# A change to a kernel

A Trainium2 kernel in raw Bass. Each change is traced through the code before it is run; then its result is given, and at the end why.

## The inputs

From the reference program:

~~~python
D_MODEL = 1024
BATCH = 1
SEQ = 512
DEPTH = 2
DEC_BATCH = 8
DEC_SEQ = 8
PAST_LEN = 4096
PAGE_SIZE = 128
N_MIXERS = 2
N_A_LAYERS = (DEPTH + 1) // 2
N_B_LAYERS = DEPTH // 2
HEAD_SIZE = 64
RWKV_HEADS = D_MODEL // HEAD_SIZE
DECAY_LORA = 64
AAA_LORA = 64
GATE_LORA = 128
GN_EPS = 6.4e-4
CONV_WIDTH = 31
LN_EPS = 1e-5
N_KEYS = 128
N_EXPERTS = N_KEYS * N_KEYS
PEER_HEADS = 8
PEER_TOPK = 16
PEER_DQ = 256
PEER_DK_HALF = PEER_DQ // 2
PEER_BLOCK = 128
RMS_EPS = 1e-6
kernel_name = "rwkv7_conformerconv_peer_hybrid_step"
_drawn_inputs = setup_inputs
def setup_inputs(seed: int = 0) -> dict:
    key = jax.random.key(seed)
    ks = iter(jax.random.split(key, 64))
    f32 = jnp.float32
    nrm = lambda shape, scale: jax.random.normal(next(ks), shape, f32) * scale
    D, A, Bn = D_MODEL, N_A_LAYERS, N_B_LAYERS
    H, N = RWKV_HEADS, HEAD_SIZE
    return {
        "x_prompt": nrm((BATCH, SEQ, D), 1.0),
        "x_sample": nrm((DEC_BATCH, DEC_SEQ, D), 1.0),
        "state_wkv": nrm((A, DEC_BATCH, H, N, N), 0.5),
        "state_shift": nrm((A, DEC_BATCH, D), 1.0),
        "state_conv": nrm((Bn, DEC_BATCH, CONV_WIDTH - 1, D), 0.5),
        "rwkv_mu": jax.random.uniform(next(ks), (A, 6, D), f32),
        "rwkv_w_rkv": nrm((A, 3, D, D), D ** -0.5),
        "rwkv_w0": nrm((A, D), 0.5) - 1.0,
        "rwkv_w1": nrm((A, D, DECAY_LORA), D ** -0.5),
        "rwkv_w2": nrm((A, DECAY_LORA, D), 0.5 * DECAY_LORA ** -0.5),
        "rwkv_a0": nrm((A, D), 0.1),
        "rwkv_a1": nrm((A, D, AAA_LORA), D ** -0.5),
        "rwkv_a2": nrm((A, AAA_LORA, D), 0.5 * AAA_LORA ** -0.5),
        "rwkv_g1": nrm((A, D, GATE_LORA), D ** -0.5),
        "rwkv_g2": nrm((A, GATE_LORA, D), GATE_LORA ** -0.5),
        "rwkv_k_k": 0.85 + nrm((A, D), 0.05),
        "rwkv_k_a": 1.0 + nrm((A, D), 0.05),
        "rwkv_r_k": nrm((A, H, N), 0.1),
        "rwkv_ln_w": 1.0 + nrm((A, D), 0.05),
        "rwkv_ln_b": nrm((A, D), 0.01),
        "rwkv_w_o": nrm((A, D, D), D ** -0.5),
        "conv_w_pw1": nrm((Bn, D, 2 * D), D ** -0.5),
        "conv_b_pw1": nrm((Bn, 2 * D), 0.01),
        "conv_w_dw": nrm((Bn, CONV_WIDTH, D), CONV_WIDTH ** -0.5),
        "conv_b_dw": nrm((Bn, D), 0.01),
        "conv_ln_g": 1.0 + nrm((Bn, D), 0.05),
        "conv_ln_b": nrm((Bn, D), 0.01),
        "conv_w_pw2": nrm((Bn, D, D), D ** -0.5),
        "conv_b_pw2": nrm((Bn, D), 0.01),
        "norm_mix": 1.0 + nrm((DEPTH, D), 0.05),
        "norm_ffn": 1.0 + nrm((DEPTH, D), 0.05),
        "peer_w_q": nrm((DEPTH, D, PEER_HEADS * PEER_DQ), D ** -0.5),
        "peer_sub_keys": nrm((DEPTH, PEER_HEADS, 2, N_KEYS, PEER_DK_HALF), PEER_DK_HALF ** -0.5),
        "peer_u": nrm((DEPTH, N_EXPERTS, D), D ** -0.5),
        "peer_v": nrm((DEPTH, N_EXPERTS, D), PEER_HEADS ** -0.5),
        "norm_final": 1.0 + nrm((D,), 0.05),
    }
def setup_inputs(seed=0):
    import zlib
    import numpy as np
    out = dict(_drawn_inputs(seed))
    spreads = {}
    factors = {'rwkv_ln_b': 2.774,
     'conv_b_pw1': 4.516,
     'conv_b_dw': 3.308,
     'conv_ln_b': 4.989,
     'conv_b_pw2': 3.636}
    for name, (base, spread) in spreads.items():
        noise = np.random.default_rng([zlib.crc32(name.encode()), seed]).standard_normal(out[name].shape)
        drawn = base * np.exp(spread * noise) if base else spread * noise
        out[name] = __import__('jax').numpy.asarray(drawn.astype(out[name].dtype))
    for name, factor in factors.items():
        out[name] = (out[name] * factor).astype(out[name].dtype)
    return out
~~~

## The kernel

This version passes the check below. Parts that the changes do not touch are left out, as marked.

~~~python
import concourse.bass as bass
from concourse import mybir
from contextlib import ExitStack
import numpy as np
F32 = mybir.dt.float32
U32 = mybir.dt.uint32
ALU = mybir.AluOpType
ACT = mybir.ActivationFunctionType
AX = mybir.AxisListType
P = 128
D = 1024
C = D // P
T = 512
SB, ST = 8, 8
NS = SB * ST
N = T + NS
HALF = N // 2
NB = T // P
HD = 64
TAPS = 31
PAST = TAPS - 1
HEADS, TOPK, NKEYS = 8, 16, 128
# ... lines 23 to 30 left out
NPAR = TAP0 + TAPS
class Steps:
    def __init__(self, sem, names, start=0, a_pass_ahead=False):
        self.sem, self.names, self.next = sem, list(names), 0
        self.start = len(self.names) if a_pass_ahead else start
    def value(self, name, i=0):
        return i * len(self.names) + (self.start + self.names.index(name) + 1)
    def all_before(self, i):
        return i * len(self.names) + self.start
    def before(self, name, i):
        assert self.start == len(self.names)
        return i * len(self.names) + (self.names.index(name) + 1)
    def begin(self, engine):
        assert self.start and self.next == 0
        engine.sem_inc(self.sem, self.start)
    def at(self, name):
        assert self.names[self.next] == name, (name, self.names[self.next])
        self.next = (self.next + 1) % len(self.names)
        return self.sem
class Region:
    def __init__(self, tensor, at=0):
        self.tensor, self.at = tensor, at
    def cut(self, *shape, parts=P, dtype=F32):
        n = int(np.prod(shape))
        view = self.tensor[0:parts, self.at:self.at + n]
        self.at += n
        assert self.at <= self.tensor.shape[1], (self.at, self.tensor.shape)
        if dtype != F32:
            view = view.bitcast(dtype)
        if len(shape) == 2:
            view = view.rearrange("p (a b) -> p a b", b=shape[1])
        if len(shape) == 3:
            view = view.rearrange("p (a b c) -> p a b c", b=shape[1], c=shape[2])
        return view
def halves(view):
    return view.rearrange("p (a b) -> p a b", b=HALF)
def of_banks(psum, bank, parts=slice(0, P)):
# ... lines 68 to 70 left out
def rmsnorm(nc, K, gain, out, store=None, ahead=()):
    n = K.name()
    x_in, constants = K.x_in, K.constants
    act_s = Steps(K.sem(f"{n}_act"), [f"square{c}" for c in range(C)] + ["root"])
    pe_s = Steps(K.sem(f"{n}_pe"), [f"summed{c}" for c in range(C)])
    dve_s = Steps(K.sem(f"{n}_dve"), [f"scaled{c}" for c in range(C)])
# ... lines 77 to 79 left out
    with nc.Block() as block:
        @block.scalar
        def _(act):
# ... lines 83 to 89 left out
            act.activation(halves(root), of_banks(K.ps, 0), ACT.Sqrt,
                                      bias=K.eps[:, 0:1], scale=1.0 / D).then_inc(act_s.at("root"), 1)
# ... lines 92 to 101 left out
        def _(dve):
# ... lines 103 to 106 left out
            for c in range(C):
                dve.scalar_tensor_tensor(out=out[:, c, :], in0=K.x[:, c, :],
                                                    scalar=K.par[:, gain, c:c + 1], in1=inv,
                                                    op0=ALU.mult, op1=ALU.mult).then_inc(dve_s.at(f"scaled{c}"), 1)
        @block.sync
        def _(sp):
            for buffer, source, loaded in ahead:
                sp.dma_start(buffer, source).then_inc(loaded, 16)
            if store is not None:
                for c in range(C):
                    sp.wait_ge(dve_s.sem, dve_s.value(f"scaled{c}"))
# ... lines 118 to 120 left out
    K.x_in, K.constants, K.level_in = [K.sem(f"x_in{j}") for j in range(C // 2)], K.sem("constants_loaded"), K.sem("level_in")
# ... lines 122 to 132 left out
def wkv(nc, K, I, normed, low_in, xm, y_out, hid_wa, hid_g, R, xm_at, wo_done, x_back, low2, prm, low_loaded, prm_loaded, wl):
# ... lines 134 to 138 left out
    at, rt, bt, kt = (factors[:, j, :] for j in range(4))
# ... lines 140 to 155 left out
    assert Q0.at <= dead_at + 3 * N
# ... lines 157 to 160 left out
    g_s = in_turn([Q3.cut(N) for _ in range(2)], Z.cut(N))
    bon = in_turn([Q3.cut(N) for _ in range(2)], Z.cut(N))
    y_s = Q3.cut(T)
    sc_state, s_tmp = [Q3.cut(P) for _ in range(2)], Q3.cut(P)
    r_tok, u_tok = Q3.cut(P), Q3.cut(P)
    yc, ysq = ([one] * (C - 1) + [Z.cut(T)] for one in (Q3.cut(T), Q3.cut(T)))
# ... lines 167 to 181 stand in the diff
        names = [f"{x}.0" for x in front.split()]
        for i in range(C):
            for x in steps:
                n = i + x.startswith("+") - x.startswith("-")
                if 0 <= n < C:
                    names.append(f"{x.lstrip('+-')}.{n}")
        return names + [f"{x[1:]}.{C - 1}" for x in steps if x.startswith("-")]
    pe_s = Steps(K.sem("wkv_pe"), passes("wa0 wa1 n1 n0 g",
                 ["bonus"] + [f"gram_{x}{e}" for x in ("L", "LT", "G", "RB", "RK") for e in range(2)]
                 + [x for l in range(1, LEVELS) for x in (f"y{l}_0", f"y{l}_1",
                                                         {1: "tok_v", 2: "tok_b", 3: "tok_k", LEVELS - 1: "+k0"}.get(l),
                                                         f"dXT{l}_0", f"dXT{l}_1") if x]
                 + "R0 +wa0 +wa1 U0 Y0 S0 R1 +k1 U1 Y1 S1 +r0 R2 U2 Y2 S2 +r1 +n1 +n0 R3 U3 +v0 Y3 S3 mean +v1 +g var".split()))
    act_s = Steps(K.sem("wkv_act"), passes("k0 k1 w0 a0 w1 a1 r0 r1 n1 n0 exps v0 v1 g",
                  ["gram_L0", "gram_L1"]
                  + [x for l in range(1, LEVELS) for x in (f"y{l}_0", f"y{l}_1",
                                                          {1: "tok_v", 2: "tok_b", 3: "tok_k"}.get(l)) if x]
                  + "+k0 R0 +w0 +a0 +w1 +a1 U0 R1 U1 +k1 +exps +r0 R2 U2 +r1 +n1 +n0 R3 U3 +v0 Y +v1 ysq +g sd".split()))
    dve_s = Steps(K.sem("wkv_dve"), passes("logs kf kk rk factors",
# ... lines 201 to 205 left out
    pool_s = Steps(K.sem("wkv_pool"), passes("", ["s_factors", "s_copies"]
                   + [f"co{l}_{e}" for l in range(1, LEVELS - 1) for e in range(2)] + ["XT_sides"]))
    assert NB == 4 and SLEVELS == 3
    ps = K.ps
    Y_AT, D_AT = P, 2 * P
    lev = lambda l, t: K.level[:, 2 * l + t, :]
    of_head = lambda e: slice(HD * e, HD * e + HD)
    of_half = lambda h: slice(h * HALF, (h + 1) * HALF)
# ... lines 214 to 227 left out
        tt, n = dve.tensor_tensor, (at.stop - at.start) // 4
# ... lines 229 to 252 left out
    with nc.Block() as block:
        @block.sync
        def _(sp):
# ... lines 256 to 258 left out
            for i in range(C):
                if i < C - 1:
                    for j, name in enumerate(("k1", "r1", "v1")):
                        if i:
                            sp.wait_ge(pe_s.sem, pe_s.value(f"{name}.{i}"))
                        else:
                            sp.wait_ge(mix_pe.sem, mix_pe.value(("key", "receptance", "value")[j]))
# ... lines 266 to 281 left out
            for j, t in enumerate((slice(0, T // 2), slice(T // 2, N))):
# ... lines 283 to 286 left out
        def _(pe):
            def project(n, src, j, h, name, bank):
                for k in range(C):
                    last = pe.matmul(ps[:, bank, 0:HALF], K.w[j][:, k, :], src[:, k, of_half(h)], start=k == 0, stop=k == C - 1)
# ... lines 291 to 293 left out
            def norm_sums(n, h):
                pe.matmul(ps[:, N_BANK[h] if n else 2 + h, 0:HALF], K.headones, sq[:, of_half(h)], start=True, stop=True).then_inc(pe_s.at(f"n{h}.{n}"), 1)
            def decay_and_rate(n, h):
                w_bank, a_bank = WA_BANK[h] if n else (2, 3)
                pe.matmul(ps[:, w_bank, 0:HALF], low2[0:HD, 0, :], hid_wa[0:HD, of_half(h)], start=True, stop=True)
                pe.matmul(ps[:, a_bank, 0:HALF], low2[HD:P, 0, :], hid_wa[HD:P, of_half(h)], start=True,
                          stop=True).then_inc(pe_s.at(f"wa{h}.{n}"), 1)
            def mixed(name, w, src, bank, k):
                pe.wait_ge(mix_dve.sem, mix_dve.value(f"{name}{k}"))
                for s in range(2):
                    last = pe.matmul(ps[:, bank + s, 0:HALF], w[:, k, :], src[:, k, of_half(s)], start=k == 0, stop=k == C - 1)
                if k == C - 1:
# ... lines 306 to 320 stand in the diff
                pe.wait_ge(low_loaded, 16)
                pe.wait_ge(mix_act.sem, mix_act.value("rate"))
                decay_and_rate(0, 0)
                for k in range(3, 6):
                    mixed("receptance", K.w[1], xm[0], 6, k)
                pe.wait_ge(act_s.sem, act_s.value("a0.0"))
                decay_and_rate(0, 1)
                for k in range(6, C):
                    mixed("receptance", K.w[1], xm[0], 6, k)
# ... lines 330 to 334 left out
                for k in range(C):
                    mixed("gate", low[:, :, P:2 * P], normed, 4, k)
                pe.wait_ge(mix_act.sem, mix_act.value("gate"))
# ... lines 338 to 362 left out
            def small_gram(i, name, left, right, bank, tiles):
                for b in range(NB):
                    for j, left_half, right_half, at_col in tiles:
                        for e in range(2):
                            col = slice(at_col + b * HD, at_col + (b + 1) * HD)
# ... lines 368 to 537 left out
        def _(act):
            def decay_and_rate(n, h):
                act.wait_ge(pe_s.sem, pe_s.value(f"wa{h}.{n}"))
                w_bank, a_bank = WA_BANK[h] if n else (2, 3)
                act.activation(sg[:, of_half(h)], ps[:, w_bank, 0:HALF], ACT.Sigmoid, bias=prm[:, W0:W0 + 1]).then_inc(act_s.at(f"w{h}.{n}"), 1)
                act.activation(av[:, of_half(h)], ps[:, a_bank, 0:HALF], ACT.Sigmoid, bias=prm[:, A0:A0 + 1]).then_inc(act_s.at(f"a{h}.{n}"), 1)
            def key(n, h):
                if n:
                    act.wait_ge(pe_s.sem, pe_s.value(f"k{h}.{n}"))
                else:
                    act.wait_ge(mix_pe.sem, mix_pe.value("key"))
                got = ps[:, K_BANK[h] if n else 4 + h, 0:HALF]
                act.activation(k_s[:, of_half(h)], got, ACT.Copy)
                act.activation(sq[:, of_half(h)], got, ACT.Square, scale=prm[:, K_K:K_K + 1]).then_inc(act_s.at(f"k{h}.{n}"), 1)
            def receptance(n, h):
                if n:
                    act.wait_ge(pe_s.sem, pe_s.value(f"r{h}.{n}"))
                else:
                    act.wait_ge(mix_pe.sem, mix_pe.value("receptance"))
                act.activation(r_s[:, of_half(h)], ps[:, R_BANK[h] if n else 6 + h, 0:HALF], ACT.Copy).then_inc(act_s.at(f"r{h}.{n}"), 1)
            def key_norm(n, h):
                act.wait_ge(pe_s.sem, pe_s.value(f"n{h}.{n}"))
                act.activation(nrm[:, of_half(h)], ps[:, N_BANK[h] if n else 2 + h, 0:HALF], ACT.Sqrt).then_inc(act_s.at(f"n{h}.{n}"), 1)
            def value(n, h):
                if n:
                    act.wait_ge(pe_s.sem, pe_s.value(f"v{h}.{n}"))
                    act.wait_ge(pool_s.sem, pool_s.value(f"s_copies.{n - 1}"))
                else:
                    act.wait_ge(mix_pe.sem, mix_pe.value("value"))
                act.activation(v_s[:, of_half(h)], ps[:, V_BANK[h] if n else h, 0:HALF], ACT.Copy).then_inc(act_s.at(f"v{h}.{n}"), 1)
            def exps(n, part):
                if part == 0:
                    act.wait_ge(dve_s.sem, dve_s.value(f"logs.{n}"))
                    act.activation(e_pos, cum, ACT.Exp, scale=-KAPPA)
                if part == 1:
                    act.activation(e_neg, cum, ACT.Exp, scale=KAPPA)
# ... lines 574 to 583 stand in the diff
            for j in range(2):
                key(0, j)
            for j in range(2):
                decay_and_rate(0, j)
            for j in range(2):
                receptance(0, j)
            key_norm(0, 1)
            key_norm(0, 0)
            for part in range(3):
                exps(0, part)
            for j in range(2):
                value(0, j)
            act.wait_ge(mix_pe.sem, mix_pe.value("gate"))
            act.activation(halves(hid_g), of_banks(ps, 4), ACT.Sigmoid).then_inc(mix_act.at("gate"), 1)
            def gate_terms(n):
                act.wait_ge(pe_s.sem, pe_s.value(f"g.{n}"))
                act.activation(halves(g_s[n]), of_banks(ps, 4), ACT.Copy).then_inc(act_s.at(f"g.{n}"), 1)
            def keep_sums(j):
                act.wait_ge(wo_summed, j + 1)
                act.activation(wo_part[:, 2 * j:2 * j + 2, :], in_two(ps[:, 4 + j, :]), ACT.Copy).then_inc(wo_kept, 1)
            gate_terms(0)
            for i in range(C):
                n, more = i + 1, i < C - 1
                for e, bank in enumerate((6, 7)):
                    act.wait_ge(pe_s.sem, pe_s.value(f"gram_L{e}.{i}"))
                    act.activation(L[:, e], by_block(ps[:, bank, 0:NB * HD]), ACT.Copy)
                    act.activation(L_low[HD:P, e], by_block(ps[HD:P, bank, NB * HD:2 * NB * HD]), ACT.Copy).then_inc(act_s.at(f"gram_L{e}.{i}"), 1)
                for l in range(1, LEVELS):
                    for g in range(2):
                        act.wait_ge(pe_s.sem, pe_s.value(f"y{l}_{g}.{i}"))
                        f = slice(0, P + HD if l < LEVELS - 1 else 2 * P)
                        act.activation(XY[g][:, :, f], ps[:, 4 * g:4 * g + 2, f], ACT.Copy).then_inc(act_s.at(f"y{l}_{g}.{i}"), 1)
                    if l <= 3:
                        j, bank, name = ((2, 6, "tok_v"), (0, 7, "tok_b"), (1, 6, "tok_k"))[l - 1]
                        act.wait_ge(pe_s.sem, pe_s.value(f"{name}.{i}"))
                        act.activation(ptok[:, j], by_block(ps[:, bank, :]), ACT.Copy).then_inc(act_s.at(f"{name}.{i}"), 1)
                def rows_R(b):
                    act.wait_ge(pe_s.sem, pe_s.value(f"R{b}.{i}"))
                    act.activation(r_tok, ps[:, 0, 0:P], ACT.Copy).then_inc(act_s.at(f"R{b}.{i}"), 1)
                def rows_U(b):
                    act.wait_ge(pe_s.sem, pe_s.value(f"U{b}.{i}"))
                    act.activation(u_tok, ps[:, 0, P:2 * P], ACT.Copy).then_inc(act_s.at(f"U{b}.{i}"), 1)
# ... lines 626 to 655 left out
                act.activation(y_s, ps[:, 1, :], ACT.Copy).then_inc(act_s.at(f"Y.{i}"), 1)
# ... lines 657 to 667 left out
                act.activation(in_two(sd[i]), ps[:, 0:2, 0:T // 2], ACT.Sqrt, bias=K.eps[:, 1:2], scale=1.0 / HD).then_inc(act_s.at(f"sd.{i}"), 1)
        @block.vector
        def _(dve):
            tt, ts, stt = dve.tensor_tensor, dve.tensor_scalar, dve.scalar_tensor_tensor
            def neighbours():
                dve.wait_ge(low_in, 32)
                hs, xs = (v[:, :, T:N].rearrange("p c (b t) -> p c b t", t=ST) for v in (normed, xx))
                tt(xx[:, :, 1:T], normed[:, :, 0:T - 1], normed[:, :, 1:T], ALU.subtract)
# ... lines 676 to 682 stand in the diff
            def logs(n):
                dve.wait_ge(prm_loaded, n * 16 + 16)
                dve.tensor_copy(ln[:, n % 2], prm[:, LN_W:LN_W + 2])
                dve.wait_ge(act_s.sem, act_s.value(f"w1.{n}"))
# ... lines 687 to 689 left out
                seqs = cum[:, T:N].rearrange("p (b t) -> p b t", t=ST)
                dve.tensor_copy(sc[:, 0:NB], blocks[:, :, P // 2 - 1])
                dve.tensor_copy(sc[:, NB:2 * NB], blocks[:, :, P - 1])
                dve.tensor_copy(sc[:, 3 * NB:3 * NB + SB], seqs[:, :, ST - 1])
                dve.drain()
                tt(sc[:, 2 * NB:3 * NB], sc[:, NB:2 * NB], sc[:, 0:NB], ALU.subtract)
                tt(blocks, blocks, unsq(sc[:, 0:NB], 2, P), ALU.subtract)
                dve.drain()
                tt(lprev, cum, sg, ALU.subtract).then_inc(dve_s.at(f"logs.{n}"), 1)
            def rated_key(n):
                dve.wait_ge(act_s.sem, act_s.value(f"{'k1' if n else 'a1'}.{n}"))
                ts(kf, av, 1.0, prm[:, K_A:K_A + 1], ALU.subtract, ALU.mult)
                dve.drain()
                stt(out=kf, in0=kf, scalar=1.0, in1=k_s, op0=ALU.add, op1=ALU.mult).then_inc(dve_s.at(f"kf.{n}"), 1)
            def reciprocal(view, part):
                w = view.shape[-1] // 4
                dve.reciprocal(view[:, part * w:(part + 1) * w], view[:, part * w:(part + 1) * w])
# ... lines 707 to 725 left out
                tt(bt, ba, e_neg, ALU.mult)
                dve.memset(sc_state[0], 0.0).then_inc(dve_s.at(f"factors.{n}"), 1)
            def last_norm(i):
# ... lines 729 to 738 stand in the diff
            for k in range(C):
                mix(2, xm[2][:, k, :], k).then_inc(mix_dve.at(f"value{k}"), 1)
            logs(0)
            rated_key(0)
            dve.wait_ge(rows_ready, 1)
            for k in range(C):
                mix(5, normed[:, k, :], k).then_inc(mix_dve.at(f"gate{k}"), 1)
            norm_floor(0)
            for part in range(4):
                reciprocal(nrm, part)
# ... lines 749 to 754 left out
            for i in range(C):
# ... lines 756 to 774 left out
                for l in range(1, LEVELS):
                    for g in range(2):
                        dve.wait_ge(pe_s.sem, pe_s.value(f"dXT{l}_{g}.{i}"))
                        if l < LEVELS - 1:
                            rows = later(XTd[:, :, 2 * g:2 * g + 2].rearrange("p e b f -> p e (b f)"), l)
                            tt(rows, rows, packed(ps[:, 4 * g:4 * g + 2, D_AT:D_AT + HD], l), ALU.add).then_inc(dve_s.at(f"XT{l}_{g}.{i}"), 1)
# ... lines 781 to 824 left out
        def _(pool):
            pool.memset(XT, 0.0).then_inc(zeroed, 1)
            pool.wait_ge(K.level_in, 16)
            for i in range(C):
                pool.wait_ge(dve_s.sem, dve_s.value(f"factors.{i}"))
                if i == 0:
                    pool.wait_ge(mix_pe.sem, mix_pe.value("gate"))
# ... lines 832 to 845 left out
                pool.tensor_copy(K.keep[:, i, 5, :], bon[i][:, T:N]).then_inc(pool_s.at(f"s_copies.{i}"), 1)
# ... lines 847 to 865 left out
def retrieval_and_conv(nc, K, I, wo_done, wo_part, x_back, last_norm_of_half):
    RING, DIAGS, LEAD, COLS = 11, 8, 2, 12
# ... lines 868 to 874 left out
    PASSES = [(p, head) for p in range(4) for head in range(HEADS)]
# ... lines 876 to 880 left out
    R = Region(K.arena)
# ... lines 882 to 888 left out
    q_sb, s_sb = R.cut(2, 3 * P), R.cut(5, 2 * NKEYS)
# ... lines 890 to 899 left out
    part = R.cut(2, TOPK)
    idx = R.cut(4, TOPK, dtype=U32)
    neg_max, gate, share, gate_sum, gate_inv = R.cut(4), R.cut(4, TOPK), R.cut(4, TOPK), R.cut(4), R.cut(4)
# ... lines 903 to 908 left out
    prods = Region(K.arena, z_at).cut(ST // 2, SB, TAPS)
# ... lines 910 to 913 left out
    ups, us_rows = [R.cut(PAST + 2 * P) for _ in range(2)], [R.cut(PAST + ST, SB) for _ in range(2)]
# ... lines 915 to 928 left out
    here = [K.sem(f"here{j}") for j in range(RING)]
    dotted, diag_ready, row_done = K.sem("dotted"), K.sem("diag_ready"), K.sem("row_done")
    index_ready, topped, exped, shared, staged = (K.sem(x) for x in ("index_ready", "topped", "exped", "shared", "staged"))
    wq_loaded, pw_loaded = K.sem("w_q_loaded"), K.sem("w_pw1_loaded")
# ... lines 933 to 941 stand in the diff
        return [f"{n}.{x}{r}" for r in range(rounds(half) if x != "copy" or half == 0 else 6)]
    TASKS = [("linear", "wA", 0), ("norm", "n0A", 0), ("tok", "k0A", 0), ("samples", "s", 1),
             ("linear", "wB", 1), ("norm", "n0B", 1), ("tok", "k0B", 1),
             ("flush", "f0A", 0), ("norm", "m1A", 0), ("conv", "cA", 0), ("norm", "n1A", 0), ("tok", "k1A", 0),
# ... lines 946 to 982 left out
    pe_b, act_b, dve_b = Steps(K.sem("bg_pe"), pe_names), Steps(K.sem("bg_act"), act_names), Steps(K.sem("bg_dve"), dve_names)
    last_out = ("n0A", "n0B", "n1A", "n1B")
    ps = K.ps
# ... lines 986 to 1011 left out
    with nc.Block() as block:
        @block.sync
        def _(sp):
            tick = Tick()
            def load_query(q):
                p, head = PASSES[q]
                if q:
                    sp.wait_ge(ask_pe.sem, ask_pe.value(over_asked(q - 1)))
                sp.dma_start(K.w9_both, I["w_q"][p // 2, head]).then_inc(wq_loaded, 16)
# ... lines 1021 to 1062 left out
            def store(n, c):
                sp.wait_ge(dve_b.sem, dve_b.value(f"{n}.glu{c}"))
                sp.dma_start(I["o_conv_p"][c], ups[c % 2][:, 2 * P:2 * P + PAST]).then_inc(stored, 16)
                sp.dma_start(I["o_conv_s"][c], us_rows[c % 2][:, ST:ST + PAST, :]).then_inc(stored, 16)
# ... lines 1067 to 1104 left out
        def _(pool):
            pool.memset(spare, 0.0).then_inc(row_done, RING)
            for s, (p, head, u) in enumerate(SEQ):
# ... lines 1108 to 1115 left out
        def _(pe):
            tick = Tick()
            def query(q, j, piece):
                p, head = PASSES[q]
                half = p % 2
                if piece == 0:
                    pe.wait_ge(wq_loaded, 16 * q + 16)
                    if j == 0 and head == 0:
                        pe.wait_ge(dve_b.sem, dve_b.value(f"{last_out[p]}.out{C - 1}"))
                    if j:
                        pe.wait_ge(ask_act.sem, ask_act.value(f"q0_{q}"))
                    elif q:
                        pe.wait_ge(ask_act.sem, ask_act.value(over_asked(q - 1)))
                for k in range(4 * piece, 4 * piece + 4):
# ... lines 1130 to 1135 stand in the diff
                    for j in range(2):
                        col = (2 * i + j) * NKEYS
                        last = pe.matmul(ps[:, 7, col:col + NKEYS], q_sb[:, j, b * P:(b + 1) * P], K.w9[j][:, C, :],
                                         start=True, stop=True)
                last.then_inc(ask_pe.at(f"{name}{q}"), 1)
            def ask(q, row):
                if row in (0, 1):
                    query(q, 0, row)
                if row in (5, 6):
                    query(q, 1, row - 5)
                if row == 10:
                    score(q, "s", (0, 1))
                if row == 14 and PASSES[q][0] % 2:
                    score(q, "t", (2,))
# ... lines 1150 to 1310 left out
            def conv(n, half, t):
                w = WIDTH[half]
                gate = ps[:, 5, w:2 * w] if half == 0 else ps[:, 6, 0:w]
                total = ps[:, 6 if half == 0 else 4, 0:w]
                part = ps[:, 5 + half, 0:2 * P]
# ... lines 1316 to 1380 left out
                yield from norm(f"m1{x}", half, t["norm"], end)
                yield from conv(f"c{x}", half, t)
                yield from norm(f"n1{x}", half, t["norm2"], f"c{x}.into_x{C - 1}")
                yield from to_tokens(f"k1{x}", half, t["tok"], f"n1{x}")
# ... lines 1385 to 1392 stand in the diff
                ask(1, row)
            for p in range(4):
                work = beside(p)
                for s in range(len(SEQ)):
                    if SEQ[s][0] != p:
                        continue
                    for j in range(PICKS[SEQ[s][2]]):
                        combine_row(s, j)
                        n = START[s] + j
                        for q in range(2, len(PASSES)):
                            ask(q, n - ASK[q])
# ... lines 1404 to 1415 left out
        def _(act):
            tick = Tick()
            def take_query(q, j):
                w = WIDTH[PASSES[q][0] % 2]
                act.wait_ge(ask_pe.sem, ask_pe.value(f"q{j}_{q}"))
                last = act.activation(q_sb[:, j, 0:w], ps[:, 7, 0:w], ACT.Copy)
# ... lines 1422 to 1427 stand in the diff
                if p >= 2 or head:
                    before = (p, head - 1, u + n - 1) if head else (p - 2, HEADS - 1, u + n - 1)
                    act.wait_ge(topped, SEQ.index(before) + 1)
                act.activation(s_sb[:, u:u + n, :], ps[:, 7, 0:n * 2 * NKEYS].rearrange("p (b f) -> p b f", b=n),
                               ACT.Copy).then_inc(ask_act.at(f"{name}{q}"), 1)
            def ask(q, row):
                half = PASSES[q][0] % 2
                if row == 4:
                    take_query(q, 0)
                if row == 9:
                    take_query(q, 1)
                if row == 13:
                    take_scores(q, "s", 2 * half, 2)
                if row == 17 and half:
                    take_scores(q, "t", NB, 1)
            def softmax(s):
                act.wait_ge(topped, s + 1)
                act.activation(neg_max[:, s % 4:s % 4 + 1], best_v[:, s % 4, 0:1], ACT.Copy, scale=-1.0)
                act.drain()
                act.activation(gate[:, s % 4, :], best_v[:, s % 4, :], ACT.Exp, bias=neg_max[:, s % 4:s % 4 + 1],
                               accum_out=gate_sum[:, s % 4:s % 4 + 1]).then_inc(exped, 1)
            def pair(s, j):
# ... lines 1450 to 1460 left out
                for k in range(2):
                    c = (g + k) % COLS
                    act.wait_ge(row_done, g + k + 1 + RING - DIAGS)
                    act.activation(diag[:, (g + k) % DIAGS, :], K.ident2, ACT.Copy, scale=coef[:, c:c + 1]).then_inc(diag_ready, 1)
            def stage(p, u):
                s = last_of(p, u)
                act.wait_ge(row_done, RING + START[s] + PICKS[u])
                if u < NB:
                    act.activation(tok[p % 2][:, u % 2, :].rearrange("p (a b) -> p a b", a=2),
                                   ps[:, 2 * (u % 2):2 * (u % 2) + 2, :], ACT.Copy).then_inc(staged, 1)
                else:
                    act.activation(tok[1][:, 2, 0:512], ps[:, 4, :], ACT.Copy).then_inc(staged, 1)
            def norm(n, half, at, x_ready):
# ... lines 1474 to 1479 left out
                act.activation(root[:, 0:WIDTH[half]], ps[:, 5, 0:WIDTH[half]], ACT.Sqrt, bias=K.eps[:, 0:1],
                               scale=1.0 / D).then_inc(act_b.at(f"{n}.root"), 1)
            def samples(n, t):
                in_pairs = lambda view: view.rearrange("p (m f) -> p m f", m=2)
                for b, t0 in enumerate(t["batch"]):
# ... lines 1485 to 1489 left out
                    act.activation(s_uv, got[:, :, 1, :], ACT.Copy).then_inc(act_b.at(f"{n}.tok.{b}"), 1)
                    yield from tick.until(t0 + 7)
                    act.wait_ge(pe_b.sem, pe_b.value(f"{n}.y1.{b}"))
                    act.activation(sy, ps[:, 4, 0:4 * NS].rearrange("p (m f) -> p m f", f=NS), ACT.Copy).then_inc(act_b.at(f"{n}.y1.{b}"), 1)
                    yield from tick.until(t0 + 14)
                    act.wait_ge(pe_b.sem, pe_b.value(f"{n}.y2.{b}"))
                    act.activation(sy[:, 0:2, :], in_pairs(ps[:, 4, 0:2 * NS]), ACT.Copy).then_inc(act_b.at(f"{n}.y2.{b}"), 1)
# ... lines 1497 to 1508 left out
                act.activation(s_sq.rearrange("p c t -> p (c t)"), ps[:, 4, :], ACT.Sqrt, bias=K.eps[:, 1:2],
                               scale=1.0 / HD).then_inc(act_b.at(f"{n}.root"), 1)
# ... lines 1511 to 1514 left out
            def root_unit(u, at):
# ... lines 1516 to 1518 left out
                act.activation(root[:, cols_h], ps[:, SUM_BANK[u], 0:cols_h.stop - cols_h.start], ACT.Sqrt, bias=K.eps[:, 0:1],
                               scale=1.0 / D).then_inc(act_b.at(f"zB{u}.root"), 1)
            def to_tokens(n, half, at, norm_name):
                yield from tick.until(at)
                if half:
                    act.wait_ge(dve_b.sem, dve_b.value(f"{norm_name}.out{C - 1}"))
                    act.activation(twice.rearrange("p c (e f) -> p c e f", e=2),
                                   unsq(h[1][:, :, 2 * P:2 * P + NS], 2, 2), ACT.Copy).then_inc(act_b.at(f"{n}.twice"), 1)
                for i, u in enumerate(UNITS[half]):
                    for e in range(2):
# ... lines 1529 to 1531 left out
                        act.activation(tok[half][:, i, e * 512:(e + 1) * 512], ps[:, BANK[e], :],
                                       ACT.Copy).then_inc(act_b.at(f"{n}.copy{r}"), 1)
            def conv(n, half, t):
                w = WIDTH[half]
                gate_in = ps[:, 5, w:2 * w] if half == 0 else ps[:, 6, 0:w]
                part = ps[:, 5 + half, 0:2 * P]
                for c in range(C):
# ... lines 1539 to 1549 left out
                    act.activation(sg[:, 0:w], gate_in, ACT.Sigmoid, bias=K.par[:, B_PG, c:c + 1]).then_inc(act_b.at(f"{n}.gated{c}"), 1)
                    yield from tick.until(at + t["chunk"] + 4)
                    act.wait_ge(pe_b.sem, pe_b.value(f"{n}.tapped{c}"))
                    act.activation(cv[half][:, c, 0:2 * P], part, ACT.Identity,
                                   bias=K.par[:, B_DW, c:c + 1]).then_inc(act_b.at(f"{n}.tap_sum{c}"), 1)
# ... lines 1555 to 1560 left out
                act.activation(root[:, 0:w], ps[:, 5, 0:w], ACT.Sqrt, bias=K.eps[:, 2:3], scale=1.0 / D).then_inc(act_b.at(f"{n}.root"), 1)
                for c in range(C):
                    yield from tick.until(t["ln"] + 14 + c // 2)
                    act.wait_ge(dve_b.sem, dve_b.value(f"{n}.scaled{c}"))
                    act.activation(cv[half][:, c, :], cv[half][:, c, :], ACT.Silu, bias=K.par[:, CLN_B, c:c + 1],
                                   scale=K.par[:, CLN_G, c:c + 1]).then_inc(act_b.at(f"{n}.silu{c}"), 1)
# ... lines 1567 to 1581 left out
                yield from norm(f"m1{x}", half, t["norm"], lambda c: end)
                yield from conv(f"c{x}", half, t)
                yield from norm(f"n1{x}", half, t["norm2"], lambda c: f"c{x}.into_x{C - 1}")
                yield from to_tokens(f"k1{x}", half, t["tok"], f"n1{x}")
# ... lines 1586 to 1593 stand in the diff
                ask(1, row)
            softmax(0)
            softmax(1)
            for p in range(4):
                work = beside(p)
                for s in range(len(SEQ)):
# ... lines 1600 to 1602 left out
                    for j in range(0, picks, 2):
# ... lines 1604 to 1612 left out
                        for q in range(2, len(PASSES)):
                            ask(q, n - ASK[q])
                            ask(q, n + 1 - ASK[q])
# ... lines 1616 to 1626 left out
        def _(dve):
# ... lines 1628 to 1643 left out
            def rank_keys(s):
                top16([(s_sb[:, SEQ[s][2], j * NKEYS:(j + 1) * NKEYS], swork[j], top_v[:, j, :], top_i[:, j, :])
# ... lines 1646 to 1654 left out
            def find_experts(s):
# ... lines 1656 to 1659 left out
                dve.tensor_reduce(out=part, in_=hit, op=ALU.add, axis=AX.X)
                dve.drain()
                b = s % 4
                for e, q in enumerate((slice(0, P),) if SEQ[s][2] < NB else (slice(0, NS), slice(NS, P))):
                    n = slice(0, TOPK) if SEQ[s][2] < NB else slice(e * HALFK, (e + 1) * HALFK)
                    last = stt(out=idx[q, b, 0:n.stop - n.start], in0=part[q, 0, n], scalar=float(NKEYS), in1=part[q, 1, n],
                               op0=ALU.mult, op1=ALU.add)
                last.then_inc(index_ready, 1)
            def choose(s, piece):
# ... lines 1669 to 1675 stand in the diff
                if piece == 2:
                    find_experts(s)
            def weigh(s):
                b = s % 4
# ... lines 1680 to 1682 left out
                if SEQ[s][2] < NB:
                    ts(share[:, b, :], gate[:, b, :], gate_inv[:, b:b + 1], None, ALU.mult).then_inc(shared, 1)
                else:
                    for e in range(2):
                        q = slice(e * NS, (e + 1) * NS)
                        last = ts(share[q, b, 0:HALFK], gate[q, b, e * HALFK:(e + 1) * HALFK], gate_inv[q, b:b + 1],
                                  None, ALU.mult)
                    last.then_inc(shared, 1)
            def dot(s, j):
# ... lines 1692 to 1697 left out
                row = ring[:, g % RING, 0:D]
                stt(out=row, in0=row, scalar=1.0, in1=tok[p % 2][:, UNITS[p % 2].index(u), :], op0=ALU.mult, op1=ALU.mult,
# ... lines 1700 to 1827 left out
            def conv(n, half, t):
                w = WIDTH[half]
                def glu(c, up, us):
# ... lines 1831 to 1836 left out
                    else:
# ... lines 1838 to 1842 left out
                        stt(out=us[:, :, PAST:], in0=ps[:, 5, 2 * P:w].rearrange("p (b t) -> p b t", t=ST),
                            in1=sg[:, 2 * P:w].rearrange("p (b t) -> p b t", t=ST), **how).then_inc(dve_b.at(f"{n}.glu{c}"), 1)
# ... lines 1845 to 1883 left out
                for c in range(C):
                    yield from tick.until(at + 3 + c // 4)
                    tt(cv[half][:, c, :], cv[half][:, c, :], mean[:, 0:w], ALU.subtract).then_inc(dve_b.at(f"{n}.centred{c}"), 1)
# ... lines 1887 to 1890 left out
                for c in range(C):
                    yield from tick.until(at + 13 + c // 4)
                    tt(cv[half][:, c, :], cv[half][:, c, :], root[:, 0:w], ALU.mult).then_inc(dve_b.at(f"{n}.scaled{c}"), 1)
# ... lines 1894 to 1964 left out
        self.par = sb("par", [P, NPAR, C])
# ... lines 1966 to 1974 left out
        self.ps = ctx.enter_context(nc.psum_tensor("psum", [P, 8, 512], F32))[:, :, :]
        cut = Region(self.cst)
# ... lines 1977 to 1981 left out
        self.w9 = [self.wbuf[:, j * (C + 1):(j + 1) * (C + 1), :] for j in range(3)]
        self.w = [w[:, 0:C, :] for w in self.w9]
        self.w9_both = self.wbuf[:, 0:2 * (C + 1), :]
    def sem(self, name):
        return self.ctx.enter_context(self.nc.semaphore(name))
# ... lines 1987 to 1993 left out
def build(nc, I):
    with ExitStack() as ctx:
        K = Kernel(nc, ctx)
# ... lines 1997 to 1999 left out
        K.small = K.arena[:, ARENA - 4 * N:ARENA]
        load_constants(nc, K, I)
        wo_done, x_back = K.sem("w_o_done"), [K.sem(f"x_back{j}") for j in range(2)]
        R = Region(K.arena, work)
# ... lines 2004 to 2010 left out
        K.low_at = ARENA - 4 * N - C * (2 * P + 2 * SB + 1)
        X = Region(K.arena, K.low_at)
        K.low, K.shift, K.new_shift = X.cut(C, 2 * P), X.cut(C, SB), X.cut(C, 1 + SB)
        low_loaded = K.sem("low1_loaded")
        rmsnorm(nc, K, NMIX0, h, ahead=[(K.low, I["low1"], low_loaded), (K.shift, I["shift"], low_loaded)] + first)
# ... lines 2016 to 2037 left out
def kernel(**inputs):
# ... lines 2039 to 2046 left out
    rows = [*a["rwkv_mu"][0], a["rwkv_w0"][0], a["rwkv_a0"][0], a["rwkv_k_k"][0], a["rwkv_k_a"][0],
# ... lines 2048 to 2051 left out
    par = np.stack(rows).reshape(NPAR, C, P)
# ... lines 2053 to 2060 left out
        both = np.concatenate([chunks(a["peer_w_q"][j]), keys[:, :, None, :]], axis=2)
# ... lines 2062 to 2083 left out
    I = {k: nc.dram_tensor(f"in_{k}", v.shape, F32, kind="ExternalInput").ap() for k, v in arrays.items()}
# ... lines 2085 to 2098 left out
~~~

## The check

Each version is built for the chip and then run in the instruction-level simulator with its race detector on. The run must end, and the outputs must be finite and agree with the reference within bounds. A version can fail by a data race, a semaphore race, a deadlock, NaN or inf, wrong values, a read of memory that it has not written, or a refusal by the build. The simulator fills memory that was never written with NaN and refuses most reads of bytes that still belong to an earlier tile.

## Change 1, to the kernel above

~~~diff
--- before.py
+++ after.py
@@ -167,15 +167,14 @@
     sd = ysq
     assert Z.at <= xm_at + 3 * C * N
     M = Region(K.arena, tmp_at)
-    tmp = [[M.cut(N) for _ in range(2)] for _ in range(2)]
+    low_mu = M.cut(C, P)
     assert M.at <= l_at + 4 * NB * HD and K.low_at >= g_at
     low, shift, new_shift = K.low, K.shift, K.new_shift
     xx = K.x
     rows_ready, shift_stored = K.sem("mix_rows_ready"), K.sem("mix_stored")
-    mix_dve = Steps(K.sem("mix_dve"), [f"{x}{k}" for k in range(C) for x in ("rate", "key")]
-                    + [f"{x}{k}" for x in ("receptance", "value", "gate") for k in range(C)])
-    mix_pe = Steps(K.sem("mix_pe"), [f"hidden{k}" for k in range(C)] + ["key", "receptance", "value", "gate"])
-    mix_act = Steps(K.sem("mix_act"), ["rate", "gate"])
+    mix_dve = Steps(K.sem("mix_dve"), ["steps"] + [f"{x}{k}" for x in ("key", "receptance", "value", "gate") for k in range(C)])
+    mix_pe = Steps(K.sem("mix_pe"), ["hidden", "key", "receptance", "value", "gate"])
+    mix_act = Steps(K.sem("mix_act"), ["scaled", "rate", "gate"])
     p_stored, zeroed = (K.sem(f"wkv_{x}") for x in ("p_stored", "zeroed"))
     wo_loaded, wo_summed, wo_kept, y_half = (K.sem(x) for x in ("w_o_loaded", "w_o_summed", "w_o_kept", "y_half"))
     def passes(front, steps):
@@ -306,15 +305,18 @@
                     last.then_inc(mix_pe.at(name), 1)
             def first_front():
                 pe.wait_ge(low_in, 32)
+                for weights, rows in ((low, normed), (low_mu, xx)):
+                    if rows is xx:
+                        pe.wait_ge(mix_dve.sem, mix_dve.value("steps"))
+                        pe.wait_ge(mix_act.sem, mix_act.value("scaled"))
+                    for k in range(C):
+                        for s in range(2):
+                            last = pe.matmul(ps[:, s, 0:HALF], weights[:, k, 0:P], rows[:, k, of_half(s)],
+                                             start=rows is normed and k == 0, stop=rows is xx and k == C - 1)
+                last.then_inc(mix_pe.at("hidden"), 1)
                 for j in range(3):
                     pe.wait_ge(wl[j], 16)
                 for k in range(C):
-                    pe.wait_ge(mix_dve.sem, mix_dve.value(f"rate{k}"))
-                    for s in range(2):
-                        for j in range(2):
-                            last = pe.matmul(ps[of_head(j), s, 0:HALF], low[:, k, of_head(j)], tmp[k % 2][j][:, of_half(s)],
-                                             start=k == 0, stop=k == C - 1)
-                    last.then_inc(mix_pe.at(f"hidden{k}"), 1)
                     mixed("key", K.w[0], xm[1], 4, k)
                 for k in range(3):
                     mixed("receptance", K.w[1], xm[0], 6, k)
@@ -574,10 +576,16 @@
                 if part == 2:
                     act.activation(e_prev, lprev, ACT.Exp, scale=-KAPPA)
                     act.activation(esc[:, n], sc, ACT.Exp, scale=-KAPPA).then_inc(act_s.at(f"exps.{n}"), 1)
+            act.wait_ge(low_in, 32)
+            for k in range(C):
+                for j in range(2):
+                    last = act.activation(low_mu[:, k, of_head(j)], low[:, k, of_head(j)], ACT.Copy,
+                                          scale=K.par[:, MU0 + 3 + j, k:k + 1])
+            last.then_inc(mix_act.at("scaled"), 1)
             act.activation(new_shift[:, :, 0:1], normed[:, :, T - 1:T], ACT.Copy)
             act.activation(new_shift[:, :, 1:], normed[:, :, T:N].rearrange("p c (b t) -> p c b t", t=ST)[:, :, :, ST - 1], ACT.Copy)
             act.drain().then_inc(rows_ready, 1)
-            act.wait_ge(mix_pe.sem, mix_pe.value(f"hidden{C - 1}"))
+            act.wait_ge(mix_pe.sem, mix_pe.value("hidden"))
             act.activation(halves(hid_wa[0:64, :]), of_banks(ps, 0, slice(0, 64)), ACT.Tanh)
             act.activation(halves(hid_wa[64:P, :]), of_banks(ps, 0, slice(64, P)), ACT.Copy).then_inc(mix_act.at("rate"), 1)
             act.wait_ge(prm_loaded, 16)
@@ -676,7 +684,8 @@
                 ts(xx[:, :, 0:1], normed[:, :, 0:1], -1.0, None, ALU.mult)
                 tt(xs[:, :, :, 0], shift, hs[:, :, :, 0], ALU.subtract)
                 for c in range(C):
-                    tt(xs[:, c, :, 1:ST], hs[:, c, :, 0:ST - 1], hs[:, c, :, 1:ST], ALU.subtract)
+                    last = tt(xs[:, c, :, 1:ST], hs[:, c, :, 0:ST - 1], hs[:, c, :, 1:ST], ALU.subtract)
+                last.then_inc(mix_dve.at("steps"), 1)
                 dve.drain()
             def mix(mu, out, k):
                 return stt(out=out, in0=xx[:, k, :], scalar=K.par[:, MU0 + mu, k:k + 1], in1=normed[:, k, :], op0=ALU.mult, op1=ALU.add)
@@ -729,10 +738,6 @@
                 yield from norm_of_half(dve, i, slice(0, T))
             neighbours()
             for k in range(C):
-                if k >= 2:
-                    dve.wait_ge(mix_pe.sem, mix_pe.value(f"hidden{k - 2}"))
-                mix(3, tmp[k % 2][0], k)
-                mix(4, tmp[k % 2][1], k).then_inc(mix_dve.at(f"rate{k}"), 1)
                 mix(1, xm[1][:, k, :], k).then_inc(mix_dve.at(f"key{k}"), 1)
             for k in range(C):
                 mix(0, xm[0][:, k, :], k).then_inc(mix_dve.at(f"receptance{k}"), 1)
@@ -933,9 +938,11 @@
     s_loaded, s_stored = K.sem("s_state_loaded"), K.sem("s_state_stored")
     bl, small, stored, out_stored = ([K.sem(f"bg_w{j}") for j in range(2)], [K.sem(f"conv_state{j}") for j in range(2)],
                                      K.sem("conv_stored"), K.sem("y_stored"))
-    asked = [f"{x}{q}" for q, (p, _) in enumerate(PASSES) for x in (("q0_", "q1_", "s") if p % 2 == 0 else ("q0_", "q1_", "s", "t"))]
+    by_unit = ["q0_0", "q1_0", "r0_0", "s0", "r1_0", "t0"]
+    asked = by_unit + [f"{x}{q}" for q, (p, _) in enumerate(PASSES) if q
+                       for x in (("q0_", "q1_", "s") if p % 2 == 0 else ("q0_", "q1_", "s", "t"))]
     ask_pe, ask_act = Steps(K.sem("ask_pe"), asked), Steps(K.sem("ask_act"), asked)
-    over_asked = lambda q: f"{'s' if PASSES[q][0] % 2 == 0 else 't'}{q}"
+    over_asked = lambda q: f"{'s' if q and PASSES[q][0] % 2 == 0 else 't'}{q}"
     each = lambda n, x: [f"{n}.{x}{c}" for c in range(C)]
     rounds = lambda half: 4 if half == 0 else 5
     def turned(n, half, x):
@@ -1130,6 +1137,25 @@
                     last = pe.matmul(ps[:, 7, 0:WIDTH[half]], K.w9[j][:, k, :], h[half][:, k, :], start=k == 0, stop=k == C - 1)
                 if piece == 1:
                     last.then_inc(ask_pe.at(f"q{j}_{q}"), 1)
+            def first_query():
+                def part(name, u, j):
+                    for k in range(C):
+                        last = pe.matmul(ps[:, 2 * u + j, 0:P], K.w9[j][:, k, :], h[0][:, k, u * P:(u + 1) * P],
+                                         start=k == 0, stop=k == C - 1)
+                    last.then_inc(ask_pe.at(f"{name}{j}_0"), 1)
+                def scores(name, u, query):
+                    pe.wait_ge(ask_act.sem, ask_act.value(query))
+                    for j in range(2):
+                        last = pe.matmul(ps[:, (7, 4)[u], j * NKEYS:(j + 1) * NKEYS], q_sb[:, j, u * P:(u + 1) * P], K.w9[j][:, C, :], start=True, stop=True)
+                    last.then_inc(ask_pe.at(name), 1)
+                pe.wait_ge(wq_loaded, 16)
+                pe.wait_ge(dve_b.sem, dve_b.value(f"{last_out[0]}.out{C - 1}"))
+                part("q", 0, 0)
+                part("q", 0, 1)
+                part("r", 1, 0)
+                scores("s0", 0, "q1_0")
+                part("r", 1, 1)
+                scores("t0", 1, "r1_0")
             def score(q, name, local):
                 pe.wait_ge(ask_act.sem, ask_act.value(f"q1_{q}" if name == "s" else f"s{q}"))
                 for i, b in enumerate(local):
@@ -1385,8 +1411,7 @@
             tick.now = 10 ** 6
             for _ in norm("n0A", 0, 0, f"wA.into_x{C // 2 - 1}"):
                 pass
-            for row in range(15):
-                ask(0, row)
+            first_query()
             for _ in to_tokens("k0A", 0, 0, "n0A"):
                 pass
             for row in range(15):
@@ -1422,6 +1447,20 @@
                 if PASSES[q][0] % 2:
                     last = act.activation(q_sb[:, j, w:w + NS], ps[:, 7, w - NS:w], ACT.Copy)
                 last.then_inc(ask_act.at(f"q{j}_{q}"), 1)
+            def take_first_query():
+                def part(name, u, j):
+                    act.wait_ge(ask_pe.sem, ask_pe.value(f"{name}{j}_0"))
+                    act.activation(q_sb[:, j, u * P:(u + 1) * P], ps[:, 2 * u + j, 0:P],
+                                   ACT.Copy).then_inc(ask_act.at(f"{name}{j}_0"), 1)
+                def scores(name, u):
+                    act.wait_ge(ask_pe.sem, ask_pe.value(name))
+                    act.activation(s_sb[:, u, :], ps[:, (7, 4)[u], 0:2 * NKEYS], ACT.Copy).then_inc(ask_act.at(name), 1)
+                part("q", 0, 0)
+                part("q", 0, 1)
+                part("r", 1, 0)
+                scores("s0", 0)
+                part("r", 1, 1)
+                scores("t0", 1)
             def take_scores(q, name, u, n):
                 p, head = PASSES[q]
                 act.wait_ge(ask_pe.sem, ask_pe.value(f"{name}{q}"))
@@ -1586,8 +1625,7 @@
             tick.now = 10 ** 6
             for _ in norm("n0A", 0, 0, lambda c: f"wA.into_x{c // 2}"):
                 pass
-            for row in range(18):
-                ask(0, row)
+            take_first_query()
             for _ in to_tokens("k0A", 0, 0, "n0A"):
                 pass
             for row in range(18):
@@ -1669,7 +1707,7 @@
                 p, head, u = SEQ[s]
                 if piece == 0:
                     q = p * HEADS + head
-                    dve.wait_ge(ask_act.sem, ask_act.value(f"{'s' if u < NB else 't'}{q}"))
+                    dve.wait_ge(ask_act.sem, ask_act.value(f"{'s' if u < NB and (q or u == 0) else 't'}{q}"))
                     rank_keys(s)
                 if piece == 1:
                     rank_pairs(s)
~~~

### Trace

1. The hunks.
- 167: `tmp` (4·N columns) gives way to `low_mu = M.cut(C, P)`; the step lists of `mix_dve`, `mix_pe`, `mix_act` change.
- 306: TensorE sums `low`·`normed`, then `low_mu`·`xx`, into banks 0 and 1; one increment `hidden`.
- 574: ScalarE waits on `low_in`, writes `low_mu`, increments `scaled`, later waits on `hidden`.
- 676: the last subtract of `neighbours` increments `steps`.
- 729: the `tmp` mixes and the waits on `hidden{k - 2}` go.
- 933: `asked` gains `by_unit`; `over_asked(0)` becomes `t0`.
- 1130, 1385: `first_query` on TensorE, banks 0 to 4 and 7.
- 1422, 1586: `take_first_query` on ScalarE, writing `q_sb`, `s_sb`.
- 1669: VectorE's wait name in `choose`.

2. Arithmetic. The old mix is `xx*mu + normed`, contracted with `low[:, k, of_head(j)]`, mu row 3 for j = 0 and row 4 for j = 1. That equals lowᵀ·normed + (mu∘low)ᵀ·xx, mu going along the contraction partitions. The new Copy uses `scale=K.par[:, MU0 + 3 + j, k:k + 1]` on the same columns, so the rows match. Columns 0:64 of `low` land on output partitions 0:64, as `of_head(0)` did. A Copy with a pointer scale already stands in `pair` (`scale=coef[:, c:c + 1]`); both operands are fp32 SBUF. `low_mu` takes 1024 columns against 2304, so the assert on `M.at` loosens, and all 16 pieces are written before `scaled`.

3. Accumulation. `start` is set for `normed`, k = 0, once for s = 0 (bank 0) and once for s = 1 (bank 1). Each bank holds one group of 16 matmuls on 128 partitions, 288 columns, under 512. `stop` falls on `xx`, k = 7. The written-bits of neither bank are cleared midway.

4. Step order and values. `mix_dve`: steps 1, key0..7 = 2..9, receptance 10..17, value 18..25, gate 26..33, matching VectorE's text. `mix_act`: scaled 1, rate 2, gate 3. `mix_pe`: hidden 1, key 2. Cycle? `steps` needs only `low_in`; `scaled` needs only `low_in`; `hidden` needs both; ScalarE waits on `hidden` after `scaled`. The chain runs one way.

5. Does `steps` cover all of `xx`? Eleven VectorE writes to disjoint parts precede or carry it. The Trainium skill, "PSUM — Partial Sum Buffer", calls the VectorE and ScalarE queues strict FIFO, says engine-attached updates fire on completion, and says matmuls complete in program order. It states no completion order for VectorE or ScalarE outright; an increment on the last of several independent writes is taken here as covering the group, for `steps` and for `scaled`. `normed` and `low` come from the `rmsnorm` block and `low_in`.

6. TensorE now reads `normed` and `xx` directly. Who overwrites `normed`? `mix(5, normed[:, k, :], k)` does, in place. Its waits: `rows_ready`, and before it `logs(0)` with `dve.wait_ge(act_s.sem, act_s.value(f"w1.{n}"))` and `rated_key(0)` on `a1.0`. ScalarE issues `decay_and_rate(0, j)` after `act.wait_ge(mix_pe.sem, mix_pe.value("hidden"))`. `hidden` rides the last of the 32 matmuls, so the wait on `w1.0` puts the overwrite behind every TensorE read. `xx = K.x` is refilled by a DMA in lines 283 to 286, which are left out; every later `pe_s` step follows `hidden` on TensorE.

7. The removed waits on `hidden0..5` guarded the reuse of `tmp` only, which is gone. The region at `tmp_at` later holds `ptok`; ScalarE writes `ptok` after `tok_v.0`, `tok_b.0` and `tok_k.0`, and that follows its wait on `hidden`, which ends the reads of `low_mu`. Could earlier writers share those bytes? `pool.memset(XT, 0.0)` has no wait, but `low_mu` covers a subset of the bytes `tmp` covered; the layout lines are left out. ScalarE's neighbours: `low_mu` writes, then `new_shift` writes, disjoint; `low` is only read.

8. `asked` values: q0_0 1, q1_0 2, r0_0 3, s0 4, r1_0 5, t0 6, q0_1 7, q1_1 8, s1 9. Both engines call `at` in the order q0_0, q1_0, r0_0, s0, r1_0, t0 (`part("r", 1, 0)` gives `r0_0`). TensorE `s0` waits ScalarE ≥ 2, `t0` waits ≥ 5; ScalarE waits TensorE 1 to 6 in turn. Each wait is met by an earlier step of the other engine, so nothing locks.

9. Banks in the first query. Parts go to 2u + j = 0, 1, 2, 3, scores to 7 and 4. Each bank is written by one group and read once after its increment, so TensorE and ScalarE never share a bank here. `s0` reads `q_sb[:, j, 0:128]`, written at values 1 and 2; `t0` reads 128:256, written at 3 and 5. `s_sb[:, u, :]` is 256 wide, as `2 * NKEYS`. The old layout put block i at column (2i + j)·128 into row u + i; the new rows 0 and 1 hold the same products.

10. Earlier users of banks 0 to 4. The `wA` linear lines are left out. `first_query` opens with a wait on `n0A.out7`, which follows the norm of x, itself behind the `wA.into_x` steps; readers feeding x are finished by then.

11. Later users. `to_tokens("k0A")` follows on TensorE and writes `ps[:, BANK[e], :]`. If `BANK` holds 4 or 7, does it wait for ScalarE's copies `s0` and `t0`? TensorE's last wait is ScalarE ≥ 5, which covers `s0` (bank 7) and banks 0 to 3, but not `t0` (bank 4). In the old code the last wait before `to_tokens` was `q1_0`, with the scores in bank 7 unread, so `BANK` cannot hold 7. `stage` reads banks 0 to 4 as row accumulators, and background `to_tokens` runs beside them; bank 4 carries only the unit u ≥ NB and the samples task. `BANK` is defined in lines left out. `ask(1, 0)` waits on `over_asked(0)` = `t0`, so query 1's write to bank 7 and every later TensorE write follow the bank 4 read.

12. Other uses of `over_asked(0)`. `load_query(1)` waits `ask_pe` ≥ 6, after the last read of `K.w9[j][:, C, :]`. Query 1's ScalarE write to `q_sb` follows `q0_1`, after `t0`.

13. `choose`: q = 0, u = 0 waits `s0` (row 0); q = 0, u = 1 waits `t0` (row 1); q = 1 gives `s1`; q = 8, u = 4 gives `t8`; q = 31 likewise. All names exist in `asked`. `take_scores` for head 1 still waits on `topped` before rewriting `s_sb`.

14. Weighing. The arithmetic, step orders and bank use close on printed lines. The riskiest new access with a printed guard is TensorE's read of `normed` against the in-place `mix(5, ...)`, closed by the wait on `w1.0` behind `hidden`. Bank 4 against `to_tokens` rests on the unprinted `BANK` and shows no fault in the printed lines. The forecast is a pass.

Verdict before the run: it passes the check (chance of passing: 77 in 100).

### Result

The version passed the check.

## Why change 1 passed

A near version failed with a data race:

~~~text
PsumBankConflict: PSUM bank conflict (core 0): Activation READ(psum) and the earlier PE WRITE(psum) both use PSUM bank 7, partitions 0-31, and nothing orders them: the earlier instruction is PE instruction #3753 and engine Activation is only synchronized with PE instructions through #3744.
Prior Instruction I-11657 :  PE Matmult out=[dt.float32@psum_set+3840:[[4096, 128], [1, 128]]] in=[dt.float32@arena_set+128:[[42346, 128], [1, 128]], dt.float32@wbuf_set:[[3456, 128], [1, 128]]] start_tensor_calc=True stop_tensor_calc=False tile_size=(128, 128) tile_position=(0, 0) 
[cut]
~~~

From that version to this one:

~~~diff
--- before.py
+++ after.py
@@ -1141,5 +1141,5 @@
                 def part(name, u, j):
                     for k in range(C):
-                        last = pe.matmul(ps[:, 7, (2 * u + j) * P:(2 * u + j + 1) * P], K.w9[j][:, k, :], h[0][:, k, u * P:(u + 1) * P],
+                        last = pe.matmul(ps[:, 2 * u + j, 0:P], K.w9[j][:, k, :], h[0][:, k, u * P:(u + 1) * P],
                                          start=k == 0, stop=k == C - 1)
                     last.then_inc(ask_pe.at(f"{name}{j}_0"), 1)
@@ -1147,6 +1147,5 @@
                     pe.wait_ge(ask_act.sem, ask_act.value(query))
                     for j in range(2):
-                        col = (2 * u + j) * NKEYS
-                        last = pe.matmul(ps[:, 0, col:col + NKEYS], q_sb[:, j, u * P:(u + 1) * P], K.w9[j][:, C, :], start=True, stop=True)
+                        last = pe.matmul(ps[:, (7, 4)[u], j * NKEYS:(j + 1) * NKEYS], q_sb[:, j, u * P:(u + 1) * P], K.w9[j][:, C, :], start=True, stop=True)
                     last.then_inc(ask_pe.at(name), 1)
                 pe.wait_ge(wq_loaded, 16)
@@ -1452,9 +1451,9 @@
                 def part(name, u, j):
                     act.wait_ge(ask_pe.sem, ask_pe.value(f"{name}{j}_0"))
-                    act.activation(q_sb[:, j, u * P:(u + 1) * P], ps[:, 7, (2 * u + j) * P:(2 * u + j + 1) * P],
+                    act.activation(q_sb[:, j, u * P:(u + 1) * P], ps[:, 2 * u + j, 0:P],
                                    ACT.Copy).then_inc(ask_act.at(f"{name}{j}_0"), 1)
                 def scores(name, u):
                     act.wait_ge(ask_pe.sem, ask_pe.value(name))
-                    act.activation(s_sb[:, u, :], ps[:, 0, 2 * u * NKEYS:2 * (u + 1) * NKEYS], ACT.Copy).then_inc(ask_act.at(name), 1)
+                    act.activation(s_sb[:, u, :], ps[:, (7, 4)[u], 0:2 * NKEYS], ACT.Copy).then_inc(ask_act.at(name), 1)
                 part("q", 0, 0)
                 part("q", 0, 1)
~~~

The easiest place to break was the first query, where TensorE runs ahead of ScalarE: `part("q", 0, 1)` follows `part("q", 0, 0)` with no wait, while ScalarE copies the first part once `q0_0` is posted. The rule is in the Trainium skill, "PSUM — Partial Sum Buffer": two engines may not use one bank and quadrant at once, even at different columns. The index `ps[:, 2 * u + j, 0:P]` meets it by giving the four parts banks 0 to 3, and `(7, 4)[u]` gives each score group its own bank.

The near version packed the parts into bank 7 at `(2 * u + j) * P`. Its message names a ScalarE read of bank 7 unordered against `I-11657`, a `start_tensor_calc=True` matmul with output `psum_set+3840`: 7·512 + 256, the part u = 1, j = 0. ScalarE is synchronized through #3744 and the write is #3753, 9 later. With 8 matmuls a part, #3744 is likely the end of `q0_0`, and the read likely the first copy.

The passing `query` also reuses bank 7, but under `if j:` it waits on `q0_{q}`; `part` has no such wait. The near version's shared score bank 0 does not hold this hazard between `s0` and `t0`: TensorE's `t0` waits on ScalarE's `r1_0` (value 5), which follows the `s0` copy (value 4). By that page a collision raises an error on the chip.

The trace in hindsight. The forecast was right. Step 9 decided it: parts in banks 0 to 3, scores in 7 and 4, each read after its own increment. Two statements, in steps 11 and 9, are false without changing the forecast. Step 11 says bank 4 carries only the unit u ≥ NB and the samples task, but `conv` also has `total = ps[:, 6 if half == 0 else 4, 0:w]`; that use comes after the wait on `t0` in `ask(1, 0)`. Step 9 says each bank is written by one group, but banks 7 and 4 each take two matmuls with `start=True, stop=True` on disjoint columns, where nothing accumulates. Step 11 left bank 4 against `to_tokens` open on the unprinted `BANK`, and its inference that `BANK` cannot hold 7 rests on the old code; step 10 rested on the left-out `wA` lines, steps 6 and 7 partly on the unprinted refill of `xx` and the layout at `tmp_at`. Step 5 assumed that an increment on the last write covers the group. The pass settles these for the simulator, not for the chip.

To carry over. When a TensorE stage is split into parts so that ScalarE can copy one part while the next is written, check that parts in flight together land in different PSUM banks, or that the next write waits for the copy. Disjoint columns of one bank on the same partitions do not suffice.
